# A change to a kernel

A Trainium2 kernel in raw Bass. Each change is traced through the code before it is run; then its result is given, and at the end why.

## The inputs

From the reference program:

~~~python
D_MODEL = 1024
BATCH = 1
SEQ = 512
DEPTH = 2
DEC_BATCH = 8
DEC_SEQ = 8
PAST_LEN = 4096
PAGE_SIZE = 128
EXPAND = 2
D_MIX = EXPAND * D_MODEL
HEAD_DIM = 64
H_A = D_MIX // (2 * HEAD_DIM)
H_B = D_MIX // (2 * HEAD_DIM)
H_KV_B = 2
R_B = H_B // H_KV_B
A_PATTERNS = ((128, 1), (512, 4), (2048, 16))
A_WINDOW = 2048
CMP_BLOCK = 32
CMP_HIDDEN = 128
SLC_BLOCK = 64
SLC_TOPN = 16
SLC_QBLOCK = 64
WIN_B = 512
WIN_QBLOCK = 128
C_DK = 128
C_DV = 128
H_C = D_MIX // C_DK
C_CHUNK = 64
N_EVEN = (DEPTH + 1) // 2
N_ODD = DEPTH // 2
ALPHA = (2 * DEPTH) ** 0.25
BETA = (8 * DEPTH) ** -0.25
SCALE = HEAD_DIM ** -0.5
LN_EPS = 1e-5
RMS_EPS = 1e-6
NEG = -1e30
FORCE = 1e4
AB_SIZES = (H_A * HEAD_DIM,) * 4 + (H_B * HEAD_DIM,) + (H_KV_B * HEAD_DIM,) * 6 + (H_B * HEAD_DIM, 3 * H_B)
AB_COLS = sum(AB_SIZES)
AB_OFFSETS = tuple(int(o) for o in np.cumsum(AB_SIZES)[:-1])
AB_VALUE_SLOTS = (2, 6, 8, 10)
kernel_name = 'hybrid_dilated_nsa_hgrn2_step'
~~~

The reference program's inputs, by name, type and shape:

~~~text
x_prompt: float32 [1, 512, 1024]
x_sample: float32 [8, 8, 1024]
cache_a_k: float32 [1, 8, 2048, 16, 64]
cache_a_v: float32 [1, 8, 2048, 16, 64]
cache_b_cmp_k: float32 [1, 320, 128, 2, 64]
cache_b_cmp_v: float32 [1, 320, 128, 2, 64]
cache_b_slc_k: float32 [1, 320, 128, 2, 64]
cache_b_slc_v: float32 [1, 320, 128, 2, 64]
cache_b_win_k: float32 [1, 8, 512, 2, 64]
cache_b_win_v: float32 [1, 8, 512, 2, 64]
state_c: float32 [1, 8, 16, 128, 128]
page_table: int32 [8, 32]
w_in_ab: float32 [1, 1024, 6960]
w_out_ab: float32 [1, 2048, 1024]
cmp_pe_k: float32 [1, 32, 64]
cmp_w1_k: float32 [1, 2048, 128]
cmp_w2_k: float32 [1, 128, 64]
cmp_pe_v: float32 [1, 32, 64]
cmp_w1_v: float32 [1, 2048, 128]
cmp_w2_v: float32 [1, 128, 64]
w_in_c: float32 [1, 1024, 8192]
c_norm_g: float32 [1, 2048]
w_out_c: float32 [1, 2048, 1024]
lb_param: float32 [2, 2048]
ln_g: float32 [2, 1024]
ln_b: float32 [2, 1024]
~~~

## The kernel

This version passes the check below. Parts that the changes do not touch are left out, as marked.

~~~python
from contextlib import ExitStack
import numpy as np
import concourse.bass as bass
from concourse import mybir
ALU = mybir.AluOpType
ACT = mybir.ActivationFunctionType
AX_X = mybir.AxisListType.X
F32 = mybir.dt.float32
I32 = mybir.dt.int32
U32 = mybir.dt.uint32
P = 128
D_MODEL = 1024
KD = D_MODEL // P
SEQ = 512
NB = 8
NT = 8
TS = NB * NT
TOK = SEQ + TS
TILES = SEQ // P
HD = 64
HA = 16
HB = 16
KVB = 2
RB = HB // KVB
PAST = 4096
PAGE = 128
WIN_A = 2048
WIN_B = 512
CB = 32
NBLK = PAST // CB
PBLK = SEQ // CB
NSEL = PAST // 64 + 1
CHID = 128
# ... lines 34 to 42 left out
QA, KA, VA, GA, QB = 0, 1024, 2048, 3072, 4096
KC, VC, KS, VS, KW, VW = 5120, 5248, 5376, 5504, 5632, 5760
GB, GL, AB_COLS = 5888, 6912, 6960
class Line:
    def __init__(self, eng, sem, start=0):
        self.eng, self.sem, self.start, self.steps = eng, sem, start, 0
# ... lines 49 to 52 left out
class Space:
# ... lines 54 to 65 left out
        for sem in Space.last.sems:
            sp.sem_clear(sem)
    def sb(self, name, shape, dt=F32):
        return self.stack.enter_context(self.nc.sbuf_tensor(f"{self.tag}_{name}", shape, dt))
    def bank(self, name, shape=(P, 512)):
        return self.stack.enter_context(self.nc.psum_tensor(f"{self.tag}_{name}", list(shape), F32))
    def sem(self, name):
        self.sems.append(self.sem_stack.enter_context(self.nc.semaphore(f"{self.tag}_{name}")))
        return self.sems[-1]
    def pool_dma_sem(self, name):
        return Space.kept.enter_context(self.nc.semaphore(f"{self.tag}_{name}"))
def turn_tokens(nc, rows, xT, ident, ident_in, page_loads, page_rows, ahead):
    with Space(nc, "t0") as s:
        x = s.sb("x", [P, TILES + 1, D_MODEL])
        turned = [s.bank(f"turned{b}", (P, 4, P)) for b in range(4)]
        x_ready = [s.sem(f"x_ready{m}") for m in range(TILES + 1)]
        turn_done, copied, ident_ready, pages_ready = (s.sem(n) for n in ("turn_done", "copied", "ident_ready", "pages_ready"))
        with nc.Block() as block:
            @block.sync
            def _(sp):
                sp.dma_start(ident[:, :], ident_in).then_inc(ident_ready, 16)
                for m, r in enumerate(rows):
                    sp.dma_start(x[0:r.shape[0], m, :], r).then_inc(x_ready[m], 16)
                for to, what, sem in ahead:
                    sp.dma_start(to, what).then_inc(sem, 16)
                for to, what in page_loads:
                    sp.dma_start(to, what, allow_slow_non_contiguous=True).then_inc(pages_ready, 16)
            @block.tensor
            def _(pe):
                pe.wait_ge(ident_ready, 16)
                for m, r in enumerate(rows):
                    n = r.shape[0]
                    pe.wait_ge(x_ready[m], 16)
                    for half in range(2):
                        t = 2 * m + half
                        if t >= 4:
                            pe.wait_ge(copied, t - 3)
                        for j in range(4):
                            k = 4 * half + j
                            last = nc.tensor.transpose(turned[t % 4][:, j, 0:n], x[0:n, m, k * P:(k + 1) * P],
                                                       ident[0:n, 0:n])
                        last.then_inc(turn_done, 1)
            @block.vector
            def _(dve):
                for m, r in enumerate(rows):
                    n = r.shape[0]
                    for half in range(2):
                        t = 2 * m + half
                        dve.wait_ge(turn_done, t + 1)
                        nc.vector.tensor_copy(xT[:, 4 * half:4 * half + 4, m * P:m * P + n],
                                              turned[t % 4][:, :, 0:n]).then_inc(copied, 1)
                idx, pages, per, rest = page_rows
                dve.wait_ge(pages_ready, 16 * len(page_loads))
                nc.vector.tensor_scalar(idx[:, :], pages[:, :], float(per), rest[:, 0:1], ALU.mult, ALU.add).then_inc(copied, 1)
                dve.wait_ge(copied, 2 * len(rows) + 1)
AB_UNITS = ([("b", KC, 408, 0, 0), ("b", KC + 408, 360, 0, 1)] + [("k", KA + 512 * i, 512, 0, i) for i in range(2)]
# ... lines 122 to 124 left out
def ab_loads(w_in, unit, w):
    wv = w_in.rearrange("e (k p) c -> p (e k) c", p=P)
    kind, c0, n, which, i = unit
    if kind in "qg" and which == 1:
        return [(w[:, k, :].rearrange("p (r g d) -> p r g d", g=KVB, d=HD)[:, :, g, :],
                 wv[:, k, c0 + 512 * g + P * i:c0 + 512 * g + P * i + P].rearrange("p (r d) -> p r d", d=HD)) for k in range(KD) for g in range(KVB)]
    if kind == "b" and i == 1:
        return [(w[:, :, 0:n], wv[:, :, c0:c0 + n]), (w[:, :, n:n + 48], wv[:, :, GL:GL + 48])]
    return [(w[:, :, 0:n], wv[:, :, c0:c0 + n])]
def project_ab(nc, xT, main, main_in, w_in, z, qT, gT, kv, kv_b, sgl, cmp_weights, pe_bias, pTc, vd, zs, ident, d, moved):
# ... lines 135 to 149 left out
        kind, c0, n, which, i = AB_UNITS[u]
# ... lines 151 to 160 left out
    stored = [Space.kept.enter_context(nc.semaphore(f"pab_stored{u}")) for u in range(2)]
# ... lines 162 to 165 left out
    n_published, n_moved = sum(len(x) for x in publish.values()), len(samples)
    published = Space.kept.enter_context(nc.semaphore("pab_published"))
    with Space(nc, "pab") as s:
# ... lines 169 to 173 left out
        w1 = gT[0][:, 0:4, :].rearrange("p a (b n) -> p (a b) n", n=CHID)
# ... lines 175 to 183 left out
        cw_in, cconst_in, w1_in = s.pool_dma_sem("cw_in"), s.pool_dma_sem("cconst_in"), s.pool_dma_sem("w1_in")
# ... lines 185 to 188 left out
        other_in, slot_in = s.sem("other_in"), [s.sem(f"slot_in{u}") for u in range(2)]
# ... lines 190 to 195 left out
        with nc.Block() as block:
            @block.sync
            def _(sp):
                def load(u):
                    sem = slot_in[u % 2] if u >= N_ROWS else (main_in, other_in)[u % 2]
                    for to, what in ab_loads(w_in, AB_UNITS[u], buffer(u)[0]):
                        sp.dma_start(to, what).then_inc(sem, 16)
# ... lines 203 to 213 left out
            def _(pe):
# ... lines 215 to 281 left out
                def rows(u):
# ... lines 283 to 385 left out
            def _(dve):
# ... lines 387 to 448 left out
                for n, (to, a, b) in enumerate(((T1[:, :, :], B12, B11), (T2[:, :, :], B22, T1[:, :, :]), (T4[:, :, :], B21, T2[:, :, :]), (B12, B22, B12))):
                    nc.vector.tensor_tensor(to, a, b, ALU.subtract).then_inc(tokens, 1)
                    dve.wait_ge(tokens, n + 1)
                line(nc.vector.memset(kc_p[:, :], 0.0))
                for u in range(NU):
                    (C11, C12, C21, C22), part, scale = places(u)
                    p0, d0 = PRODUCTS * u, DVE_READS * u
                    def add(out, bank, more):
                        nc.vector.scalar_tensor_tensor(out=out, in0=part(bank), scalar=scale, in1=more, op0=ALU.mult, op1=ALU.add).then_inc(dve_read, 1)
# ... lines 458 to 476 left out
            def _(pool):
                def load_first(u):
                    wa = cmp_weights[u][1]
                    pool.dma_start(w1, wa.rearrange("e (k p) n -> p (e k) n", p=P)).then_inc(w1_in, 16)
                def sum_of(to, a, b, op):
                    nc.gpsimd.tensor_tensor(to, a, b, op).then_inc(sums, 1)
                for u in range(NU):
# ... lines 484 to 508 left out
                    for name, src, c, n in publish.get(u - 1, ()):
                        pool.wait_ge(dve_read, DVE_READS * u)
                        pool.wait_ge(act_read, ACT_READS * u)
                        to = d[name].rearrange("e b (m p) h x -> p (e b m) (h x)", p=P)
                        pool.dma_start(to, src[:, :, c:c + n]).then_inc(published, 16)
    def move_rows(pool, n):
        if n == 0:
            rows_stored(pool)
        c, width, sample, rows = samples[n]
        out = d[f"out{sample}"].rearrange("e b t h d -> (e b) t (h d)")[:, rows - NT:rows, :]
        pool.dma_start(out, z[SEQ:TOK, c:c + width].rearrange("(b t) n -> b t n", t=NT)).then_inc(moved, 16)
    def all_moved(engine):
        engine.wait_ge(moved, 16 * n_moved)
    def all_published(engine):
        engine.wait_ge(published, 16 * n_published)
# ... lines 524 to 527 left out
class Norm:
    def __init__(self, nc, s, gain, bias, layer):
        self.nc = nc
        self.r = s.sb("r", [P, D_MODEL])
# ... lines 532 to 534 left out
        self.gain = s.sb("gain", [P, D_MODEL])
        self.bias = s.sb("bias", [P, D_MODEL])
# ... lines 537 to 539 left out
    def load(self, sp):
        sp.dma_start(self.gain[:, :], self.gain_row.broadcast_to([P, D_MODEL])).then_inc(self.gain_ready, 16)
        sp.dma_start(self.bias[:, :], self.bias_row.broadcast_to([P, D_MODEL])).then_inc(self.gain_ready, 16)
# ... lines 543 to 550 left out
        line(nc.vector.bn_aggr(self.mv[0:n, :], self.stats[0:n, :, :]))
        nc.vector.tensor_scalar(self.rstd[0:n, 0:1], self.mv[0:n, 1:2], LN_EPS, None, ALU.add).then_inc(self.var_ready, 1)
        dve.wait_ge(self.std_ready, m + 1)
        line(nc.vector.reciprocal(self.rstd[0:n, 0:1], self.rstd[0:n, 1:2]))
        line(nc.vector.tensor_scalar(self.r[0:n, :], self.r[0:n, :], self.mv[0:n, 0:1], self.rstd[0:n, 0:1],
                                     ALU.subtract, ALU.mult))
        line(nc.vector.tensor_tensor(self.r[0:n, :], self.r[0:n, :], self.gain[0:n, :], ALU.mult))
# ... lines 558 to 564 stand in the diff
    LAG, RING, TURNED, BEHIND = 3, 4, 4, 5
    ORDER = (1, 3, 0, 2)
    with Space(nc, "ap") as s:
        bias = [s.sb(f"bias{u}", [P, 2, SEQ]) for u in range(2)]
        kT_a = [s.sb(f"kTa{u}", [P, SEQ]) for u in range(2)]
        kT_b = {"S": s.sb("kTs", [P, SEQ]), "W": s.sb("kTw", [P, SEQ])}
        sc = [[s.sb(f"sc{u}{h}", [P, SEQ]) for h in range(2)] for u in range(RING)]
        pT = [s.sb(f"pT{u}", [P, 2 * SEQ]) for u in range(TURNED)]
        nmax, den, rden = (s.sb(n, [P, RING, 2]) for n in ("nmax", "den", "rden"))
# ... lines 574 to 594 left out
        def keys_of(u):
            kind, p, grp = UNITS[u]
# ... lines 597 to 602 left out
        with nc.Block() as block:
            @block.sync
            def _(sp):
                def store(grp):
                    sp.wait_ge(o_read, grp + 1)
                    sp.dma_start(out[grp], gT[grp // 8][:, grp % 8, :]).then_inc(stored, 16)
                for grp in range(16):
                    if grp >= 2:
                        sp.wait_ge(s_read, 8 * (grp - 1 if grp - 2 < 8 else 8 + 2 * (grp - 9)))
# ... lines 612 to 617 stand in the diff
                ahead(sp)
                for grp in range(12, 16):
                    store(grp)
            @block.tensor
            def _(pe):
                def scores(i):
                    u, m, cols = job(i)
                    kind, p, grp = UNITS[u]
                    if i % TILES == 0 and u in KEYS_OF:
                        pe.wait_ge(key_ready, n_keys[u])
                    for h in range(2):
# ... lines 629 to 631 left out
                        nc.tensor.matmul(bS[i % 2][h][:, 0:cols], qT[0 if kind == "A" else 1][r, p, m * P:(m + 1) * P],
                                         keys_of(u)[r, 0:cols], start=True, stop=True).then_inc(s_done, 1)
                def turn(i):
# ... lines 635 to 640 left out
                    for h in range(2):
                        for j in range(m + 1):
                            for half in range(2):
                                r, at = slice(HD * half, HD * half + HD), (h * (m + 1) + j) * HD
                                last = nc.tensor.transpose(bT[half][:, at:at + HD], sc[i % RING][h][r, j * P:(j + 1) * P], ident[r, r])
                                if h == 1 and j == m:
                                    last.then_inc(t_done[half], 1)
                def turn_keys(u):
                    kind, p, grp = UNITS[u]
# ... lines 650 to 659 left out
                def weigh(i):
                    u, m, cols = job(i)
                    kind, p, grp = UNITS[u]
# ... lines 663 to 665 left out
                    if i % TILES == 0:
                        if kind != "W" and grp >= 2:
                            pe.wait_ge(o_read, grp - 1)
# ... lines 669 to 692 left out
            def _(act):
                for i in STEPS:
# ... lines 695 to 701 left out
                    if 0 <= i < NJ:
                        u, m, cols = job(i)
                        for h in range(2):
                            act.wait_ge(s_read, 2 * i + h + 1)
                            at = sc[i % RING][h][:, 0:cols]
                            nc.scalar.activation(at, at, ACT.Exp, bias=nmax[:, i % RING, h:h + 1], scale=-1.0,
                                                 accum_out=den[:, i % RING, h:h + 1]).then_inc(exp_done, 1)
# ... lines 709 to 717 left out
            def _(dve):
                for i in STEPS:
                    if 0 <= i < NJ:
                        u, m, cols = job(i)
                        kind, p, grp = UNITS[u]
                        if i % TILES == 0 and kind != "W":
                            dve.wait_ge(bias_in[grp % 2], 16 * (grp // 2) + 16)
                        for h in range(2):
                            dve.wait_ge(s_done, 2 * i + h + 1)
                            if i >= RING and h == 0:
                                dve.wait_ge(t_done[0], place[i - RING] + 1)
                                dve.wait_ge(t_done[1], i - RING + 1)
                            nc.vector.tensor_tensor_reduce(out=sc[i % RING][h][:, 0:cols], in0=bS[i % 2][h][:, 0:cols],
                                                           in1=bias[grp % 2][:, h, SEQ - cols:SEQ], scale=-1.0, scalar=3e38,
                                                           op0=ALU.add, op1=ALU.min,
                                                           accum_out=nmax[:, i % RING, h:h + 1]).then_inc(s_read, 1)
                    if 0 <= i - 1 < NJ:
                        dve.wait_ge(exp_done, 2 * i)
                        if i - 1 >= RING:
                            dve.wait_ge(p_ready, 2 * (i - 1 - RING) + 2)
# ... lines 738 to 745 left out
                    if 0 <= i - BEHIND - 1 < NJ and (i - BEHIND - 1) % TILES == TILES - 1:
                        u = (i - BEHIND - 1) // TILES
                        kind, p, grp = UNITS[u]
# ... lines 749 to 754 left out
            def _(pool):
                for i in range(NJ):
                    u, m, cols = job(i)
                    kind, p, grp = UNITS[u]
# ... lines 759 to 770 left out
def merge_ahead(h, w_rows, ahead):
    return ([(ahead[:, k * D_MODEL:(k + 1) * D_MODEL], w_rows[k * P:(k + 1) * P, :]) for k in range(MERGE_W)]
            + [(ahead[:, MERGE_W * D_MODEL + k * SEQ:MERGE_W * D_MODEL + (k + 1) * SEQ], h[k]) for k in range(MERGE_H)])
MERGE_W, MERGE_H = 3, 2
def merge(nc, h, z, o_a, o_cmp, o_slc, o_win, x_prompt, x_sample, w_out, ln_g, ln_b, x1, x1T, ident, arena, ahead_in, rows_stored, loads, next_weights, kept_rows, kept_in):
    n, rows = TS, slice(SEQ, TOK)
    with Space(nc, "mab") as s:
        ahead = arena[0]
# ... lines 779 to 781 left out
        hT = [ahead[:, MERGE_W * D_MODEL + k * SEQ:MERGE_W * D_MODEL + (k + 1) * SEQ] if k < MERGE_H else hT_rest[:, k - MERGE_H, :] for k in range(16)]
        ins, gl = s.sb("ins", [n, 6, D_MODEL]), s.sb("gl", [n, 3, HB])
        sig, sgl = s.sb("sig", [n, 2, D_MODEL]), s.sb("sgl", [n, 3, HB])
# ... lines 785 to 795 left out
        with nc.Block() as block:
# ... lines 797 to 829 left out
            def _(act):
                act.wait_ge(in_ready, 16 * 7)
                nc.scalar.activation(sig[:, :, :], ins[:, 0:2, :], ACT.Sigmoid).then_inc(sig_ready, 1)
                nc.scalar.activation(sgl[:, :, :], gl[:, :, :], ACT.Sigmoid).then_inc(sig_ready, 1)
# ... lines 834 to 884 left out
            def _(pe):
# ... lines 886 to 908 left out
                for k in range(16):
# ... lines 910 to 913 left out
                    if k >= 12:
# ... lines 915 to 920 left out
                        for j in range(4):
                            c = (4 * (b % 2) + j) * P
                            last = nc.tensor.transpose(bank[:, j, 0:n], ins[:, 2 - b // 2, c:c + P], ident[0:n, 0:n])
# ... lines 924 to 939 left out
class Count:
    def __init__(self, start=0):
        self.start, self.n = start, 0
    def next(self):
        self.n += 1
        return self.start + self.n
# ... lines 946 to 958 stand in the diff
        q, k_new = (ring[NF][0:TS, i, :] for i in range(2))
        q_own = s.sb("q_own", [P, NB, NP, QUAD])
        kT_new = s.sb("kT_new", [P, NP, TS])
        kT = [s.sb(f"kT{u}", [P, NP, 2 * P]) for u in range(3)]
        sc = [s.sb(f"sc{u}", [P, KEYS]) for u in range(2)]
        pT, pT_new = s.sb("pT", [P, NK, P]), s.sb("pT_new", [NT, P])
        bias, own = s.sb("bias", [P, KEYS]), s.sb("own", [P, 4, HD])
        nmax3, nmax, den, rden = s.sb("nmax3", [P, 3]), s.sb("nmax", [P, 1]), s.sb("den", [P, 1]), s.sb("rden", [P, 1])
        wide = s.sb("wide", [P, 4, HD])
# ... lines 968 to 974 stand in the diff
            s.sem(n) for n in ("bias_ready", "zeroed", "scored", "s_read", "max_ready", "exp_done"))
        den_ready, weighed, o_read, wide_ready, on_ready = (s.sem(n) for n in ("den_ready", "weighed", "o_read", "wide_ready", "on_ready"))
        parts = [(0, n) for n in range(NF)]
# ... lines 978 to 983 stand in the diff
                both(engine, turned, key_fill(b, n, 1) + 1)
            else:
                engine.wait_ge(weighed, NF * b + n - NF + 1)
        def last_read(engine, slot):
            for i in (slot, slot + 1):
                freed(engine, max(at for at in range(len(parts)) if at % RING == i))
# ... lines 990 to 996 left out
        with nc.Block() as block:
            @block.sync
            def _(sp):
                def load(at):
                    b, n = parts[at]
                    slot, f = ring[at % RING], n % NF
                    big, last = (kc, kl) if n < NF else (vc, vl)
                    if at == NF:
                        both(sp, turned, 1)
                    if at >= RING:
                        freed(sp, at - RING)
                    if f < 4:
                        sp.dma_start(slot[:, :, :], big[b, :, 2 * f:2 * f + 2, :]).then_inc(slot_in[at % RING], 16)
                    else:
                        sp.dma_start(slot[:, :, :].rearrange("p r c -> p (r c)"), last[b, 96:128, 1, :, :]).then_inc(slot_in[at % RING], 16)
                def store(b):
                    sp.wait_ge(on_ready, b + 1)
# ... lines 1014 to 1022 stand in the diff
                    if b < NB:
                        if b >= 2:
                            sp.wait_ge(weighed, NF * (b - 1))
                        sp.dma_start(v_new[b % 2][:, :], z[SEQ + b * NT:SEQ + (b + 1) * NT, VA:VA + D_MODEL]).then_inc(new_in[b % 2], 16)
                    if b >= 4:
                        store(b - 4)
                for slot, w, arrived in next_weights:
                    last_read(sp, slot)
                    sp.dma_start(homes[slot // 2][0:HD, :].rearrange("d (c n) -> d c n", n=CHID),
                                 w.rearrange("e (c d) n -> d (e c) n", d=HD)).then_inc(arrived, 16)
                for slot, w, arrived in next_weights:
                    sp.wait_ge(arrived, 16)
                    sp.dma_start(homes[slot // 2][HD:P, :], homes[slot // 2][0:HD, :]).then_inc(arrived, 16)
# ... lines 1036 to 1038 left out
            def _(pool):
                for slot, rows, arrived in next_rows:
                    last_read(pool, slot)
                    pool.indirect_dma_start(homes[slot // 2], None, rows.rearrange("e n (s c) g d -> (e n s) (c g d)", c=CB),
                                            bass.IndirectOffsetOnAxis(ap=idx[:, 0:1], axis=0)).then_inc(arrived, 16)
            @block.tensor
            def _(pe):
# ... lines 1046 to 1049 left out
                def keys(b, f):
                    at = place[b, f]
                    pe.wait_ge(slot_in[at % RING], 16 * (at // RING) + 16)
# ... lines 1053 to 1061 left out
                def scores(b, f):
# ... lines 1063 to 1065 left out
                    for half in range(2):
                        for c in range(4):
                            j, rows = 2 * c + half, slice(QUAD * c, QUAD * (c + 1))
                            last = nc.tensor.matmul(bS[f // 2][rows, 2 * P * (f % 2):2 * P * (f % 2 + 1)], q_own[:, b, j, :],
                                                    kT[(NF * b + f) % 3][:, j, :], start=(half == 0), stop=(half == 1))
                    if f == NF - 1:
                        for half in range(2):
                            for c in range(4):
                                j, rows = 2 * c + half, slice(QUAD * c, QUAD * (c + 1))
# ... lines 1075 to 1077 left out
                def turn_weights(b):
                    pe.wait_ge(exp_done, b + 1)
                    for i in range(2):
# ... lines 1081 to 1087 left out
                        if i == 1:
                            for half in range(2):
                                r = slice(HD * half, HD * half + HD)
                                nc.tensor.transpose(pair[half][0:NT, 2 * HD:3 * HD], sc[b % 2][r, NK * P:KEYS], ident[r, r]).then_inc(turned[half], 1)
                def weigh(b):
# ... lines 1093 to 1096 left out
                    for c in range(4):
                        rows, cols = slice(QUAD * c, QUAD * (c + 1)), slice(4 * HD * c, 4 * HD * (c + 1))
                        nc.tensor.matmul(bO[rows, 0:4 * HD], pT_new[:, rows], v_new[b % 2][:, cols], start=True, stop=False)
                    for f in range(NF):
                        at = place[b, NF + f]
                        pe.wait_ge(slot_in[at % RING], 16 * (at // RING) + 16)
                        for t in range(2):
                            for c in range(4):
                                rows, cols = slice(QUAD * c, QUAD * (c + 1)), slice(4 * HD * c, 4 * HD * (c + 1))
# ... lines 1106 to 1108 left out
                pe.wait_ge(new_in_ring, 32)
# ... lines 1110 to 1125 left out
            def copy_key(eng, copy, half, b, f):
                for i in range(2):
                    n = key_fill(b, f, i)
                    eng.wait_ge(turned[half], n + 1)
                    if NF * b + f >= 3:
                        eng.wait_ge(scored, NF * b + f - 2)
                    to = kT[(NF * b + f) % 3][:, 4 * i:4 * i + 4, :].rearrange("p j (t h k) -> p j t h k", t=2, h=2)[:, :, :, half, :]
                    copy(to, bT[n % 2][half][:, :].rearrange("p (j t k) -> p j t k", j=4, t=2)).then_inc(copied[half], 1)
            def copy_weights(eng, copy, half, b):
                r = slice(HD * half, HD * half + HD)
                for i in range(2):
                    n = weight_fill(b, i)
                    eng.wait_ge(turned[half], n + 1)
                    if b >= 1:
                        eng.wait_ge(weighed, NF * b)
# ... lines 1141 to 1160 left out
            def _(dve):
# ... lines 1162 to 1182 left out
                for half in range(2):
                    for hh in range(2):
                        r, at = slice(HD * hh, HD * hh + HD), 2 * NT * half + NT * hh
                        to = q_own[r, :, :, at:at + NT].rearrange("p b (c s) t -> p b c s t", s=2)[:, :, :, half, :]
# ... lines 1187 to 1212 left out
def compress_sample(nc, z, pools, idx, weights, pe_bias, x, x_in, kc, vc, next_rows, first, first_in, qd, kT_new, loads, ident, w1, w1_in, x_first_in):
    NU, FILLS, EACH = 2 * NB, 4, 8
    pool_rows = [p.rearrange("e n (s c) g d -> (e n s) (c g d)", c=CB) for p in pools]
    with Space(nc, "cmp") as s:
        q = s.sb("q", [TS, RB, KVB, HD])
        k_old = s.sb("k_old", [TS, 2, P])
        xT = [s.sb(f"xT{u}", [P, CB, P]) for u in range(2)]
# ... lines 1220 to 1227 left out
        with nc.Block() as block:
# ... lines 1229 to 1257 left out
            def _(pe):
                def fill(i, f):
# ... lines 1260 to 1265 left out
                    rows = first[0] if i == 1 else x[u]
# ... lines 1267 to 1343 left out
            def _(dve):
# ... lines 1345 to 1354 left out
                def queries():
                    dve.wait_ge(setup, 1)
                    dve.wait_ge(zeroed, 1)
                    for g in range(KVB):
                        rows = slice(g * HD, (g + 1) * HD)
# ... lines 1360 to 1373 left out
def attend_sample_b(nc, z, pools, idx, win_k, win_v, first, first_in, second, kc, vc, qd, kT_new, consts, const_ready, o_cmp, o_slc, o_win, ident, ahead):
# ... lines 1375 to 1379 left out
    with Space(nc, "sb") as s:
        xk, xv = ([x, y] for x, y in zip(first, second))
        xwk, xwv = ([s.sb(f"{n}{u}", [P, 4, P]) for u in range(2)] for n in ("xwk", "xwv"))
        v_new = [s.sb(f"v_new{u}", [NT, 2, P]) for u in range(2)]
# ... lines 1384 to 1429 left out
        with nc.Block() as block:
            @block.sync
            def _(sp):
                def load(b):
                    u = b % 2
                    if b >= 2:
                        sp.wait_ge(o_done, b - 1)
                    sp.dma_start(xwk[u][:, :, :], wk[b]).then_inc(w_in[u], 16)
                    sp.dma_start(xwv[u][:, :, :], wv[b]).then_inc(w_in[u], 16)
                    for j, c in enumerate((VS, VW)):
                        sp.dma_start(v_new[u][:, j, :], z[SEQ + b * NT:SEQ + (b + 1) * NT, c:c + P]).then_inc(w_in[u], 16)
# ... lines 1441 to 1790 left out
def first_head(w_in, ahead):
    wv = w_in.rearrange("e (k p) (s c) -> p (e k) s c", p=P, s=4)
    to = ahead[:, :].rearrange("p (s k c) -> p s k c", s=4, k=KD)
    return [(to[:, at], wv[:, :, c, 0:P]) for c, at in enumerate((1, 2, 0, 3))]
def recurrence(nc, xT, w_in, consts, const_ready, state0, state_p, state_s, oT, ident, moves, arena, ahead_in, next_weights, next_rows, next_in, bR, spare, spare_free):
# ... lines 1796 to 1799 left out
    with Space(nc, "rec") as s:
# ... lines 1801 to 1830 left out
        rows = [s.sb(f"rows{u}", [P, 2 * P]) for u in range(2)]
# ... lines 1832 to 1837 left out
        stored, moved = s.pool_dma_sem("stored"), s.pool_dma_sem("moved")
# ... lines 1839 to 2379 left out
    def all_stored(sp):
        sp.wait_ge(stored, 32 * HC)
        sp.wait_ge(moved, 16 * 4 * NB)
# ... lines 2383 to 2467 left out
SCRATCH = {"z": (TOK, AB_COLS), "h": (16, P, SEQ), "x1": (TILES, P, D_MODEL)}
for _n in ("oA", "ocmp", "oslc", "owin"):
    SCRATCH[_n] = (TOK, D_MODEL)
def old_rows(d):
    pairs = []
    for src, dst, rows in ((d["cache_a_k"], d["out4"], WIN_A), (d["cache_a_v"], d["out5"], WIN_A),
                           (d["cache_b_win_k"], d["out16"], WIN_B), (d["cache_b_win_v"], d["out17"], WIN_B)):
        flat = "e b r h d -> (e b) r (h d)"
        pairs.append((dst.rearrange(flat)[:, 0:rows - NT], src.rearrange(flat)[:, NT:rows]))
    return pairs
def build(nc, d):
    with ExitStack() as top:
        Space.kept, Space.last = top, None
        def keep(stack, name, shape, dt=F32):
            return stack.enter_context(nc.sbuf_tensor(name, shape, dt))
        def sem(name):
            return top.enter_context(nc.semaphore(name))
        arena = [keep(top, f"arena{i}", [P, 4 * D_MODEL]) for i in range(3)]
        ahead = arena[0]
        ident = keep(top, "ident", [P, P])
        pe_bias = [keep(top, f"pe_bias{u}", [P, 1]) for u in range(2)]
        idx, pages = (keep(top, n, [P, NB], I32) for n in ("page_idx", "pages"))
        rest = keep(top, "place_in_page", [P, 1])
        per = PAGE // CB
        page_loads = [(pages[r:P:per, :], d["page_table"].rearrange("b j -> j b")) for r in range(per)] + [(rest[:, :], d["block_of_page"])]
        xp = d["x_prompt"].rearrange("b (m p) c -> (b m) p c", p=P)
        xp2, xs2 = d["x_prompt"].rearrange("b t c -> (b t) c"), d["x_sample"].rearrange("b t c -> (b t) c")
# ... lines 2495 to 2554 stand in the diff
        x1 = keep(top, "x1", [P, TILES + 1, D_MODEL])
        x1T = keep(top, "x1T", [P, KD, TOK])
        x1_kept = [sem(f"x1_kept{u}") for u in range(2)]
        def rows_stored(sp):
            a_stored(sp)
            b_stored(sp)
        def load_consts(sp):
            for to, what in rec_consts:
                sp.dma_start(to[:, :], what).then_inc(rec_const_ready, 16)
            sp.dma_start(lbp[:, :, :], d["lb_param"].rearrange("l (h p) -> p l h", p=P), allow_slow_non_contiguous=True).then_inc(rec_const_ready, 16)
            sp.dma_start(gain[:, :], d["c_norm_g"].rearrange("e (h p) -> p (e h)", p=P), allow_slow_non_contiguous=True).then_inc(rec_const_ready, 16)
        def load_head(sp):
            for to, what in first_head(d["w_in_c"], ahead):
                sp.dma_start(to, what).then_inc(rec_in, 16)
        out_rows = [a[:, k * D_MODEL:(k + 1) * D_MODEL] for a in arena[0:2] for k in range(4)]
        def load_out(sp, first, arrived):
            for k in range(first, first + 4):
                sp.dma_start(out_rows[k], d["w_out_c"].rearrange("e r c -> (e r) c")[k * P:(k + 1) * P, :]).then_inc(arrived, 16)
        merge(nc, d["h"], d["z"], d["oA"], d["ocmp"], d["oslc"], d["owin"], xp2, xs2, d["w_out_ab"], d["ln_g"], d["ln_b"], x1, x1T, ident,
              arena, merge_in, rows_stored, load_consts, load_head, d["x1"], x1_kept)
        oT = keep(top, "oT", [P, HC, TOK])
        three = [top.enter_context(nc.psum_tensor(f"three{i}", [P, 512], F32)) for i in range(3)]
        rec_stored = recurrence(nc, x1T, d["w_in_c"], [to for to, what in rec_consts] + [lbp, gain], rec_const_ready,
                                d["state_c"].rearrange("e b h k v -> (e b) h k v"),
                                d["out18"].rearrange("e b h k v -> (e b h) k v"), d["out19"].rearrange("e b h k v -> (e b) h k v"),
                                oT, ident, old_rows(d), arena, rec_in,
                                [lambda sp: load_out(sp, 0, out_in[0]), lambda sp: load_out(sp, 4, out_in[1])], out_rows, out_in, three, [x1[:, m, :] for m in range(TILES)], x1_kept)
# ... lines 2582 to 2635 left out
    for name, shape in SCRATCH.items():
        d[name] = nc.dram_tensor(f"scratch_{name}", shape, F32, kind="Internal").ap()
    for i, shape in enumerate(OUT_SHAPES):
# ... lines 2639 to 2642 left out
~~~

## The check

Each version is built for the chip and then run in the instruction-level simulator with its race detector on. The run must end, and the outputs must be finite and agree with the reference within bounds. A version can fail by a data race, a semaphore race, a deadlock, NaN or inf, wrong values, a read of memory that it has not written, or a refusal by the build. The simulator fills memory that was never written with NaN and refuses most reads of bytes that still belong to an earlier tile. The race detector takes semaphore waits and drains, with what follows from them, as order. Queue order serves between TensorE's matmuls and transposes, except in the row-tile case below; on another engine it does not order a compute instruction's write after an earlier compute instruction's read, whatever the distance. It also counts as data races, when nothing orders them, two engines on one PSUM bank and 32-partition quadrant, reads included; two matmuls from different row tiles of one tiling mode into one bank and quadrant; and two Pool instructions in which different Q7 cores both read or both write the same 16 partitions, the cores being counted from each operand's start partition. A wait on an engine's compute instruction covers its earlier compute instructions. Most reads of SBUF or PSUM bytes last written under another tensor's name are refused, padding included.

## Change 1, to the kernel above

~~~diff
--- before.py
+++ after.py
@@ -558,7 +558,7 @@
     def scalar(self, act, m, n):
         act.wait_ge(self.var_ready, m + 1)
         self.nc.scalar.activation(self.rstd[0:n, 1:2], self.rstd[0:n, 0:1], ACT.Sqrt).then_inc(self.std_ready, 1)
-def attend_prompt(nc, qT, gT, kv, kv_b, sgl, pTc, vd, ident, bias_p, out, n_moved, move_rows, all_moved, ahead):
+def attend_prompt(nc, qT, gT, kv, kv_b, sgl, pTc, vd, ident, bias_p, out, n_moved, move_rows, all_moved, early, ahead):
     UNITS = [("A", p, p) for p in range(8)] + [(kind, r, 8 + r) for r in range(RB) for kind in "SW"]
     NU, NJ = len(UNITS), TILES * len(UNITS)
     KEYS_OF = {u for u, (kind, p, grp) in enumerate(UNITS) if kind == "A" or p == 0}
@@ -612,6 +612,8 @@
                     sp.dma_start(bias[grp % 2][:, :, :], bias_p[grp]).then_inc(bias_in[grp % 2], 16)
                     if grp == 2:
                         s.clear_last(sp)
+                    if grp == 3:
+                        early(sp)
                     if grp >= 4:
                         store(grp - 4)
                 sp.wait_ge(pv_done, TILES * 8)
@@ -946,13 +948,13 @@
 def cache_parts(cache):
     return (cache.rearrange("e b (p r) h d -> (e b) p r (h d)", r=16),
             cache.rearrange("e b (a s q r) h d -> (e b) a s q (r h d)", s=2, q=4, r=2))
-def attend_sample_a(nc, z, cache_k, cache_v, o, on, ident, consts, arena, later, ring_in, new_in_ring, idx, next_rows, next_weights):
+def attend_sample_a(nc, z, cache_k, cache_v, o, on, ident, consts, arena, late, ring_in, late_in, new_in_ring, idx, next_rows, next_weights):
     NP, NF, NK, RING = HA // 2, 5, 10, 13
     KEYS = NK * P + NT
     QUAD = 4 * NT
     (kc, kl), (vc, vl) = cache_parts(cache_k), cache_parts(cache_v)
     with Space(nc, "sa") as s:
-        homes = [a[:, :] for a in arena] + [a[:, :, :].rearrange("p c k -> p (c k)") for a in later]
+        homes = [a[:, :] for a in arena] + [late[:, 4 * D_MODEL * u:4 * D_MODEL * (u + 1)] for u in range(2)]
         ring = [a[:, 2 * D_MODEL * i:2 * D_MODEL * (i + 1)].rearrange("p (r k) -> p r k", r=2) for a in homes for i in range(2)]
         ring += [s.sb(f"ring{i}", [P, 2, D_MODEL]) for i in range(10, RING)]
         v_new = [s.sb(f"v_new{u}", [NT, D_MODEL]) for u in range(2)]
@@ -968,7 +970,7 @@
         bT = [[s.bank(f"bT{w}{half}") for half in range(2)] for w in range(2)]
         bS = [s.bank(f"bS{i}") for i in range(3)]
         bO = s.bank("bO")
-        slot_in = ring_in + [s.sem(f"slot_in{i}") for i in range(NF, RING)]
+        slot_in = ring_in + [s.sem("slot_in5")] + late_in + [s.sem(f"slot_in{i}") for i in range(10, RING)]
         new_in, turned, copied = ([s.sem(f"{n}{u}") for u in range(2)] for n in ("new_in", "turned", "copied"))
         stored = [s.pool_dma_sem(f"stored{u}") for u in range(2)]
         bias_ready, zeroed, scored, s_read, max_ready, exp_done = (
@@ -978,6 +980,7 @@
         for b in range(1, NB + 1):
             parts += [(b, n) for n in range(NF - 1) if b < NB] + [(b - 1, NF + n) for n in range(NF)] + [(b, NF - 1) for _ in range(b < NB)]
         place = {part: at for at, part in enumerate(parts)}
+        there = [0, 1, 2, 3, 4, 6, 7, 8, 9]
         def freed(engine, at):
             b, n = parts[at]
             if n < NF:
@@ -1014,9 +1017,10 @@
                     sp.dma_start(o[SEQ + b * NT:SEQ + (b + 1) * NT, :].rearrange("t (h d) -> h t d", d=HD), on[b % 2][:, :]).then_inc(stored[b % 2], 16)
                 sp.dma_start(bias[:, :], consts["bias_a_s"]).then_inc(bias_ready, 16)
                 sp.dma_start(own[:, :, :].rearrange("p h d -> p (h d)"), consts["own_head"]).then_inc(bias_ready, 16)
+                load(10)
                 for b in range(NB + 1):
                     for at, part in enumerate(parts):
-                        if at >= NF and part in ([(b, n) for n in range(NF)] + [(b - 1, NF + n) for n in range(NF)]):
+                        if at not in there + [10] and part in ([(b, n) for n in range(NF)] + [(b - 1, NF + n) for n in range(NF)]):
                             load(at)
                     if b == 0:
                         s.clear_last(sp)
@@ -2495,60 +2499,66 @@
         x_rows = [xp[m] for m in range(TILES)] + [xs2]
         moved, w_first_in = sem("moved"), sem("w_first_in")
         cmp_weights = ((d["cmp_pe_k"], d["cmp_w1_k"], d["cmp_w2_k"]), (d["cmp_pe_v"], d["cmp_w1_v"], d["cmp_w2_v"]))
-        with ExitStack() as s:
-            hT = [keep(s, f"gT{i}", [P, 8, SEQ]) for i in range(2)]
-            kv = [a[:, :].rearrange("p (m c) -> p m c", m=TILES) for a in arena[0:2]]
-            qT = [arena[2][:, :].rearrange("p (g t) -> p g t", g=8), keep(s, "qT1", [P, 8, SEQ])]
-            kv_b = keep(s, "kv_b", [P, TILES, GB - KC + 3 * HB])
-            sgl = keep(s, "sgl", [P, TILES, 3 * HB])
-            pTc = [keep(s, f"pTc{g}", [P, SEQ]) for g in range(KVB)]
-            vd = keep(s, "vd", [P, KVB, P // PBLK, HD])
-            zs = [keep(s, f"zs{u}", [P, 256]) for u in range(2)]
-            with ExitStack() as s2:
-                xT, main = keep(s2, "xT", [P, KD, TOK]), keep(s2, "pab_w", [P, 7 * D_MODEL])
-                first_unit = [(to, what, w_first_in) for to, what in
-                              ab_loads(d["w_in_ab"], AB_UNITS[0], main[:, 0:4096].rearrange("p (k c) -> p k c", k=KD))]
-                turn_tokens(nc, x_rows, xT, ident, d["ident"], page_loads, (idx, pages, per, rest), first_unit)
-                n_moved, move_rows, all_moved, all_published, z_stored = project_ab(nc, xT, main, w_first_in, d["w_in_ab"], d["z"], qT, hT, kv, kv_b, sgl, cmp_weights, pe_bias, pTc, vd, zs,
-                                    ident, d, moved)
-            ring_in, new_in_ring = [sem(f"ring_in{i}") for i in range(5)], sem("new_in_ring")
-            def load_keys(sp):
-                all_published(sp)
-                z_stored(sp)
-                kc, kl = cache_parts(d["cache_a_k"])
-                slots = [a[:, 2 * D_MODEL * i:2 * D_MODEL * (i + 1)] for a in arena for i in range(2)]
-                for i, c in enumerate((QA, KA)):
-                    sp.dma_start(slots[5][0:TS, i * D_MODEL:(i + 1) * D_MODEL], d["z"][SEQ:TOK, c:c + D_MODEL]).then_inc(new_in_ring, 16)
-                for f in range(4):
-                    sp.dma_start(slots[f].rearrange("p (r c) -> p r c", r=2), kc[0, :, 2 * f:2 * f + 2, :]).then_inc(ring_in[f], 16)
-                sp.dma_start(slots[4], kl[0, 96:128, 1, :, :]).then_inc(ring_in[4], 16)
-            h_stored = attend_prompt(nc, qT, hT, kv, kv_b, sgl, pTc, vd, ident, d["bias_p"], d["h"], n_moved, move_rows, all_moved, load_keys)
-        w_out_ab = d["w_out_ab"].rearrange("e r c -> (e r) c")
-        merge_in, rec_in, rec_const_ready = (sem(n) for n in ("merge_ahead_in", "rec_w0_in", "rec_const_ready"))
-        out_in = [sem(f"out_ahead_in{i}") for i in range(2)]
-        with ExitStack() as s:
-            x_cmp = [arena[i][:, :].rearrange("p (c k) -> p c k", k=P) for i in (1, 0)]
-            first = [keep(s, f"first_{n}", [P, CB, P]) for n in "kv"]
-            w1 = [arena[2][:, :].rearrange("p (c n) -> p c n", n=CHID), first[1]]
-            w1_in, x_first_in = [sem(f"cmp_w1{u}_in") for u in range(2)], sem("cmp_x_first_in")
-            x_cmp_in = [sem(f"cmp_x{u}_in") for u in range(2)]
-            cmp_rows, slc_rows = (d["cache_b_cmp_k"], d["cache_b_cmp_v"]), (d["cache_b_slc_k"], d["cache_b_slc_v"])
-            on = [keep(s, f"oA_rows{u}", [P, HD]) for u in range(2)]
-            a_stored = attend_sample_a(nc, d["z"], d["cache_a_k"], d["cache_a_v"], d["oA"], on, ident, d, arena, first, ring_in, new_in_ring, idx,
-                                       ((2, cmp_rows[0], x_cmp_in[0]), (6, cmp_rows[1], x_first_in)), ((4, cmp_weights[0][1], w1_in[0]), (8, cmp_weights[1][1], w1_in[1])))
-            kc, vc = (keep(s, n, [P, NB, P]) for n in ("kc", "vc"))
-            first_in, sb_const_ready = [sem(f"first_{n}_in") for n in "kv"], sem("sb_const_ready")
-            qd, kT_new = keep(s, "qd", [P, NB, KVB, RB, NT]), keep(s, "kT_new", [P, 2, TS])
-            sb_consts = [(keep(s, f"sb_{n}", [P, d[n].shape[1]]), d[n]) for n in ("slc_base", "slc_slope", "slc_new", "bias_win_s", "group_sum")]
-            compress_sample(nc, d["z"], cmp_rows, idx, cmp_weights, pe_bias, x_cmp, x_cmp_in, kc, vc, slc_rows, first, first_in,
-                            qd, kT_new, [(to[:, :], what, sb_const_ready) for to, what in sb_consts], ident, w1, w1_in, x_first_in)
-            arena, ahead = arena[::-1], arena[2]
-            def load_merge(sp):
-                h_stored(sp)
-                for to, what in merge_ahead(d["h"], w_out_ab, ahead):
-                    sp.dma_start(to, what).then_inc(merge_in, 16)
-            b_stored = attend_sample_b(nc, d["z"], slc_rows, idx, d["cache_b_win_k"], d["cache_b_win_v"], first, first_in, x_cmp, kc, vc, qd, kT_new,
-                                       [to for to, what in sb_consts], sb_const_ready, d["ocmp"], d["oslc"], d["owin"], ident, load_merge)
+        with ExitStack() as until_merge:
+            late = keep(until_merge, "late", [P, 8 * D_MODEL])
+            first = [late[:, 4 * D_MODEL * u:4 * D_MODEL * (u + 1)].rearrange("p (c k) -> p c k", c=CB) for u in range(2)]
+            with ExitStack() as s:
+                hT = [keep(s, f"gT{i}", [P, 8, SEQ]) for i in range(2)]
+                kv = [a[:, :].rearrange("p (m c) -> p m c", m=TILES) for a in arena[0:2]]
+                qT = [arena[2][:, :].rearrange("p (g t) -> p g t", g=8), keep(s, "qT1", [P, 8, SEQ])]
+                kv_b = keep(s, "kv_b", [P, TILES, GB - KC + 3 * HB])
+                sgl = keep(s, "sgl", [P, TILES, 3 * HB])
+                pTc = [keep(s, f"pTc{g}", [P, SEQ]) for g in range(KVB)]
+                vd = keep(s, "vd", [P, KVB, P // PBLK, HD])
+                zs = [keep(s, f"zs{u}", [P, 256]) for u in range(2)]
+                with ExitStack() as s2:
+                    xT, main = keep(s2, "xT", [P, KD, TOK]), late[:, 0:7 * D_MODEL]
+                    first_unit = [(to, what, w_first_in) for to, what in
+                                  ab_loads(d["w_in_ab"], AB_UNITS[0], main[:, 0:4096].rearrange("p (k c) -> p k c", k=KD))]
+                    turn_tokens(nc, x_rows, xT, ident, d["ident"], page_loads, (idx, pages, per, rest), first_unit)
+                    n_moved, move_rows, all_moved, all_published, z_stored = project_ab(nc, xT, main, w_first_in, d["w_in_ab"], d["z"], qT, hT, kv, kv_b, sgl, cmp_weights, pe_bias, pTc, vd, zs,
+                                        ident, d, moved)
+                ring_in, late_in, new_in_ring = [sem(f"ring_in{i}") for i in range(5)], [sem(f"late_in{i}") for i in range(4)], sem("new_in_ring")
+                def load_late(sp):
+                    (kc, kl), (vc, vl) = cache_parts(d["cache_a_k"]), cache_parts(d["cache_a_v"])
+                    for i, rows in enumerate([kc[1, :, 2 * f:2 * f + 2, :] for f in (1, 2, 3)] + [vc[0, :, 0:2, :]]):
+                        sp.dma_start(late[:, 2 * D_MODEL * i:2 * D_MODEL * (i + 1)].rearrange("p (r c) -> p r c", r=2), rows).then_inc(late_in[i], 16)
+                def load_keys(sp):
+                    all_published(sp)
+                    z_stored(sp)
+                    kc, kl = cache_parts(d["cache_a_k"])
+                    slots = [a[:, 2 * D_MODEL * i:2 * D_MODEL * (i + 1)] for a in arena for i in range(2)]
+                    for i, c in enumerate((QA, KA)):
+                        sp.dma_start(slots[5][0:TS, i * D_MODEL:(i + 1) * D_MODEL], d["z"][SEQ:TOK, c:c + D_MODEL]).then_inc(new_in_ring, 16)
+                    for f in range(4):
+                        sp.dma_start(slots[f].rearrange("p (r c) -> p r c", r=2), kc[0, :, 2 * f:2 * f + 2, :]).then_inc(ring_in[f], 16)
+                    sp.dma_start(slots[4], kl[0, 96:128, 1, :, :]).then_inc(ring_in[4], 16)
+                h_stored = attend_prompt(nc, qT, hT, kv, kv_b, sgl, pTc, vd, ident, d["bias_p"], d["h"], n_moved, move_rows, all_moved, load_late, load_keys)
+            w_out_ab = d["w_out_ab"].rearrange("e r c -> (e r) c")
+            merge_in, rec_in, rec_const_ready = (sem(n) for n in ("merge_ahead_in", "rec_w0_in", "rec_const_ready"))
+            out_in = [sem(f"out_ahead_in{i}") for i in range(2)]
+            with ExitStack() as s:
+                x_cmp = [arena[i][:, :].rearrange("p (c k) -> p c k", k=P) for i in (1, 0)]
+                w1 = [arena[2][:, :].rearrange("p (c n) -> p c n", n=CHID), first[1]]
+                w1_in, x_first_in = [sem(f"cmp_w1{u}_in") for u in range(2)], sem("cmp_x_first_in")
+                x_cmp_in = [sem(f"cmp_x{u}_in") for u in range(2)]
+                cmp_rows, slc_rows = (d["cache_b_cmp_k"], d["cache_b_cmp_v"]), (d["cache_b_slc_k"], d["cache_b_slc_v"])
+                on = [keep(s, f"oA_rows{u}", [P, HD]) for u in range(2)]
+                a_stored = attend_sample_a(nc, d["z"], d["cache_a_k"], d["cache_a_v"], d["oA"], on, ident, d, arena, late, ring_in, late_in, new_in_ring, idx,
+                                           ((2, cmp_rows[0], x_cmp_in[0]), (6, cmp_rows[1], x_first_in)), ((4, cmp_weights[0][1], w1_in[0]), (8, cmp_weights[1][1], w1_in[1])))
+                kc, vc = (keep(s, n, [P, NB, P]) for n in ("kc", "vc"))
+                first_in, sb_const_ready = [sem(f"first_{n}_in") for n in "kv"], sem("sb_const_ready")
+                qd, kT_new = keep(s, "qd", [P, NB, KVB, RB, NT]), keep(s, "kT_new", [P, 2, TS])
+                sb_consts = [(keep(s, f"sb_{n}", [P, d[n].shape[1]]), d[n]) for n in ("slc_base", "slc_slope", "slc_new", "bias_win_s", "group_sum")]
+                compress_sample(nc, d["z"], cmp_rows, idx, cmp_weights, pe_bias, x_cmp, x_cmp_in, kc, vc, slc_rows, first, first_in,
+                                qd, kT_new, [(to[:, :], what, sb_const_ready) for to, what in sb_consts], ident, w1, w1_in, x_first_in)
+                arena, ahead = arena[::-1], arena[2]
+                def load_merge(sp):
+                    h_stored(sp)
+                    for to, what in merge_ahead(d["h"], w_out_ab, ahead):
+                        sp.dma_start(to, what).then_inc(merge_in, 16)
+                b_stored = attend_sample_b(nc, d["z"], slc_rows, idx, d["cache_b_win_k"], d["cache_b_win_v"], first, first_in, x_cmp, kc, vc, qd, kT_new,
+                                           [to for to, what in sb_consts], sb_const_ready, d["ocmp"], d["oslc"], d["owin"], ident, load_merge)
         rec_consts = [(keep(top, "scan_on", [P, TOK]), d["scan_on"]), (keep(top, "pair_all", [P, SEQ], I32), d["pair_all"]),
                       (keep(top, "pair_own", [TS, TS], I32), d["pair_own"][0:TS, 0:TS]), (keep(top, "row_own", [TS, NB // 2]), d["row_own"])]
         lbp, gain = keep(top, "lbp", [P, 2, HC]), keep(top, "norm_gain", [P, HC])
~~~

### Trace

1. The diff, in order.
- `attend_prompt` gains a parameter `early`, called on the sync queue at `grp == 3`, after `clear_last` at group 2.
- `attend_sample_a` takes `late` and `late_in`. `homes[3]` and `homes[4]` become the two 4096-column halves of `late`.
- `slot_in` becomes `ring_in + slot_in5 + late_in + slot_in10..12`.
- `there` lists the parts that are loaded elsewhere.
- `load(10)` moves before the loop, and the loop condition changes to `at not in there + [10]`.
- In `build`, `late` [P, 8192] lives until the merge. `main` is its first 7168 columns and `first` is two rearranged views of it. There are four new semaphores `late_in`, and `load_late` fills four ring slots.

2. Do the preloaded rows match the parts? `parts` starts with (0,0) to (0,4) at 0..4. The trip b=1 appends (1,0) to (1,3) at 5..8, (0,5) to (0,9) at 9..13, and (1,4) at 14. So at 6, 7, 8 are keys of sample 1 with f=1, 2, 3, and at 9 is (0,5), the value part with f=0.
`load_late` enumerates `kc[1, :, 2 * f:2 * f + 2, :] for f in (1, 2, 3)` and then `vc[0, :, 0:2, :]`. These are exactly what `load` would have issued.

3. Do the bytes match the slots? `ring` takes two halves of each home, so slot 6 is `homes[3]` columns 0..2047, which is `late[:, 0:2048]`. Slot 7 is 2048..4095, slot 8 is 4096..6143 and slot 9 is 6144..8191. `load_late` writes `late[:, 2 * D_MODEL * i:...]` for i=0..3, the same ranges, also in an r=2 view. Each slot is written in full.

4. Semaphore indices: 5 + 1 + 4 + 3 = 13 = RING, so `late_in[i]` is `slot_in[6 + i]`. The consumer for at=6 waits `16 * (6 // 13) + 16` = 16, which is one DMA. The next use of slot 6 is at=19, with wait 32, whose DMA is issued after `freed(sp, 6)`. Only one DMA of a slot is in flight at a time. The `late_in` semaphores come from `top`, so `clear_last`, which iterates over `Space.last.sems`, does not clear them. `ring_in` has the same lifetime.

5. Is every part loaded exactly once? At b=0 the candidates are (0,n), at 0..4, all in `there`. At b=1 they are (1,n), at 5, 6, 7, 8, 14, and (0,5..9), at 9..13. The loop now issues 5, 11, 12, 13, 14; 6..9 come from `load_late` and 10 from the early call. At b=2 the parts lie above 14, with no exclusions, and so on to b=8, which takes only (7,5..9). Nothing is missing or doubled. Part 5 still waits `both(sp, turned, 1)`, because slot 5 first holds the new queries and keys. Part 13 still waits for part 0.

6. Can `load(10)` stall or touch wrong bytes? at=10 is (0,6), so f=1, the source is `vc[0, :, 2:4, :]` and the slot is `ring10`. It is neither NF nor at least RING, so it has no wait and no new cycle. Its semaphore belongs to the new space, and clearing the last space's semaphores leaves it alone. PE waits 16 for it; the next use, at=23, waits 32.

7. Is `late` free at group 3? Earlier readers of `main` are the projection's operand readers. At `grp == 3` the sync engine has passed `sp.wait_ge(s_read, 8 * (grp - 1 ...))`, which is 16. `s_read` is raised by DVE after `dve.wait_ge(s_done, ...)`, and `s_done` by matmuls later on PE than every projection matmul. The Trainium skill, in "TensorE: Matmul & The Clock Gate", says that matmuls complete in program order, so PE's reads are finished, and DVE's earlier instructions are covered by `s_read`. A Pool sum of weights feeds PE, which must wait for it; its exact lines are left out. DMA loads into `main` were waited on before PE read them. This closes for the printed consumers.

8. Does anything else write `late` between group 3 and the sample attention? `load_keys` writes only `arena` slots. The `ap` space allocates while `late` is held, so its tensors cannot overlap it. Closed.

9. Names. `main`, ring slots 6..9, `first` and `w1[1]` are all views of the one tensor `late`. The compress loads into slots 6 and 8 write `homes[3]` and `homes[4]`, each 4096 columns, the size of `first[0]` and `first[1]`. The reads in `compress_sample` and `attend_sample_b` then see bytes written under the same name. `ring10` now lies on other old bytes, but its DMA covers it whole before PE reads it.

10. Do the views remain legal where handles stood? `first[0] if i == 1 else x[u]` and `zip(first, second)` already mix `first` with arena views of the same shape. `indirect_dma_start(homes[slot // 2], ...)` gets a two-dimensional [P, 4096] view, as before. `main[:, 0:4096]` is a slice of a view, as used elsewhere.

11. The shift in layout. If space is reused from the bottom, `first` formerly lay on the bytes of `gT`. Now `gT` follows `late`, and in the sample phase `on`, `ring10..12` and `v_new` fall there. `gT` is the source of the stores `out[grp]`, whose semaphore is waited on through `h_stored` only in `load_merge`. Could `load(10)` or the `v_new` load overwrite a store's source?
In the old layout the DMAs into slots 6..9 hit these same bytes, from the same queue, with no printed wait on `stored` between. What orders them is in left-out lines: the block's exit, the space's exit or the tail of `attend_prompt`. Being before entry to the new space, any of these would cover `load(10)` too. Only an ordering placed inside `clear_last` would separate the cases, since `load(10)` comes before it. The printed part of that function only clears semaphores. The residue is a risk, not a finding.

12. Engine reads of those bytes: the old queue also issues the `bias` and `own` DMAs and `clear_last` with no wait at the head of the space. The clear at b=0 has no wait before it, so the engines must meet before it; that mechanism is left out.

13. Space in `attend_prompt`, which now carries `late`, in bytes per partition. Arena 49152, ident 512, small ones about 80, late 32768, gT 32768, qT1 16384, kv_b 13056, sgl 768, pTc 4096, vd 4096, zs 2048: 155728.
The printed `ap` tensors: bias 8192, kT_a 4096, kT_b 4096, sc 16384, pT 16384, three small 96: 49248. The sum is 204976. "SBUF — State Buffer" in the Trainium skill gives about 208 KiB usable, leaving about 7,900 for lines 574 to 594, which are left out. This is tight but not exceeded by printed lines.

14. Space in `project_ab`: 155728 plus xT 18432 is 174160, leaving about 38,700 for the `pab` space, whose tensors are left out. Growth there is 4096. In the sample phases `late` replaces two `first` tensors of the same total, so their totals are unchanged. Four semaphores now live to the end instead of inside one space; the full count cannot be formed.

15. Weighing. Indices, slots, counts, names and the reuse of `main` all close. The riskiest new access is `load_late` writing over the projection's weights, closed by `sp.wait_ge(s_read, 16)` through `s_done`. The remaining doubts are space in `attend_prompt` and `project_ab`, ranked first since a refusal would come at build, and then in-flight stores from `gT` under the shifted layout. Neither is shown to fail, so a pass is forecast.

Verdict before the run: it passes the check (chance of passing: 75 in 100).

### Result

The version failed with a data race.

~~~text
RaceCondition: Single-core race (core 0)
WRITE(sa_v_new0) without proper synchronization with prior op READ(gT1) that updates ap_stored to 224, but this WRITE only waited on ap_stored >= 176. Both are SDMA packets (numbered per (queue, engine) ring, over the whole run, in the order their producers registered them): prior is packets on HWDGE queue of SP (qSPDynamicHW) engines 0,1,2,3,4,5,6,7,8,9,10,11,12,13,14,15 (#255 on engine 0); current is packets on HWDGE queue of SP (qSPDynamicHW) engines 0,1,2,3,4,5,6,7 (#261 on engine 0): the two DMAs spray these bytes over their engines differently (or the simulator does not know which engine [cut]
Prior Instruction I-2809 :  SP DMACopy wait:S[ap_o_read]>=14 out=[dt.float32@scratch_h_set+851968:[[512, 128], [1, 512]]] in=[dt.float32@gT1_set+2560:[[4096, 128], [1, 512]]] queue=qSPDynamicHW mode=Copy oob_is_err=True cce_op=AluOpType.bypass single_packet=False ant_dge_precooked=True  update:S[ap_stored]+=16
Current Instruction I-7444 :  SP DMACopy out=[dt.float32@sa_v_new0_set:[[1024, 8], [1, 1024]]] in=[dt.float32@scratch_z_set+3565568:[[6960, 8], [1, 1024]]] queue=qSPDynamicHW mode=Copy oob_is_err=True cce_op=AluOpType.bypass single_packet=False ant_dge_precooked=True  update:S[sa_new_in0]+=16
  F
~~~

## Trying a fix

Step 11 raised this risk but left it open. `ap_stored` 224 is the fourteenth store, group 13, reading `gT1` from column 2560; the SP queue had only waited for 176, eleven stores. In the sample phase `late` (32768 bytes) now lies below the old `gT` bytes, set off by `late = keep(until_merge, ...)`. Past `on` (512) and three ring slots (24576), `v_new[0]` likely starts at 25088, over `gT1` columns 2176 to 3199, groups 12 to 14; `v_new[1]` reaches 14 and 15. A 128-partition load can follow the store in each ring. This one has 8 partitions on engines 0 to 7; the message is cut after the differing spray. A repair must await all sixteen stores. `h_stored(sp)` after `load(10)` covers both `v_new` loads and later spaces; its `load_merge` call comes too late.

~~~diff
--- before.py
+++ after.py
@@ -949,5 +949,5 @@
     return (cache.rearrange("e b (p r) h d -> (e b) p r (h d)", r=16),
             cache.rearrange("e b (a s q r) h d -> (e b) a s q (r h d)", s=2, q=4, r=2))
-def attend_sample_a(nc, z, cache_k, cache_v, o, on, ident, consts, arena, late, ring_in, late_in, new_in_ring, idx, next_rows, next_weights):
+def attend_sample_a(nc, z, cache_k, cache_v, o, on, ident, consts, arena, late, ring_in, late_in, new_in_ring, h_stored, idx, next_rows, next_weights):
     NP, NF, NK, RING = HA // 2, 5, 10, 13
     KEYS = NK * P + NT
@@ -1019,4 +1019,5 @@
                 sp.dma_start(own[:, :, :].rearrange("p h d -> p (h d)"), consts["own_head"]).then_inc(bias_ready, 16)
                 load(10)
+                h_stored(sp)
                 for b in range(NB + 1):
                     for at, part in enumerate(parts):
@@ -2545,5 +2546,5 @@
                 cmp_rows, slc_rows = (d["cache_b_cmp_k"], d["cache_b_cmp_v"]), (d["cache_b_slc_k"], d["cache_b_slc_v"])
                 on = [keep(s, f"oA_rows{u}", [P, HD]) for u in range(2)]
-                a_stored = attend_sample_a(nc, d["z"], d["cache_a_k"], d["cache_a_v"], d["oA"], on, ident, d, arena, late, ring_in, late_in, new_in_ring, idx,
+                a_stored = attend_sample_a(nc, d["z"], d["cache_a_k"], d["cache_a_v"], d["oA"], on, ident, d, arena, late, ring_in, late_in, new_in_ring, h_stored, idx,
                                            ((2, cmp_rows[0], x_cmp_in[0]), (6, cmp_rows[1], x_first_in)), ((4, cmp_weights[0][1], w1_in[0]), (8, cmp_weights[1][1], w1_in[1])))
                 kc, vc = (keep(s, n, [P, NB, P]) for n in ("kc", "vc"))
~~~

The wait for all stores now precedes both `v_new` loads, so no store still reads `gT1` when they write. The stores were issued earlier on the same queue, so no cycle arises. `load(10)` stays ahead; by the layout it touches only groups 0 to 4, within the 176 already waited for. `ap_stored` must survive the clears, as `load_merge` already needs. No memory or semaphore is added. A second race from the shifted layout may still be hidden, which is the main doubt. Chance of passing: 84 in 100.

The patched version passed the check.

The pass confirms that waiting through `h_stored(sp)` removes the race; nothing was run on a chip. That it awaits all sixteen stores rests on left-out lines. "A repair must await all sixteen stores" is too strong: by the assumed packing the b=0 load overlaps groups 12 to 14 and the b=1 load into `v_new[1]` reaches group 15, but tensors placed elsewhere need no wait. The patch cures the fault, giving up overlap of the later sync loads with the last stores; `load(10)` stays ahead.

## Why change 1 failed

By the DMA page of the Trainium skill, without a completion wait a later write follows an earlier read only within one queue of one engine; nothing else orders DMAs across engines. Before the change, if tensors are packed in order, `first` lay on the bytes of `gT` and `v_new[0]` on those of `kv_b`, clear of the stores' source. `v_new[0]` has not moved: `late`, held below `gT`, pushed `gT` up by 32768 bytes, so that `gT1` now lies under it. A chip could be harmed too: rows of `h` could receive V data.

The trace in hindsight. Step 11 went wrong. It raised the right question, "Could `load(10)` or the `v_new` load overwrite a store's source?", then discounted it by analogy: the old loads into slots 6..9 hit the same bytes, so one unseen wait must cover both. It never asked how the two loads differ in shape.

The old loads span 128 partitions, as the stores do, so sharing the stores' rings likely protected them with no semaphore. `v_new` is `[NT, D_MODEL]`, eight partitions, and its loads do not have that protection.

The sums were available from `hT`, `on`, `ring` and `v_new`. So was the missing wait: before the patched version, the printed code called `h_stored(sp)` only in `load_merge`, well after these loads, while groups 12 to 15 are stored last. The step carried its argument through only for `load(10)` and gave `v_new` no byte range. The byte totals of step 13 recount correctly.

To carry over. When a change moves SBUF tensors, be it the source of DMA stores that may still be in flight or the tensors written after it, compute the byte ranges of both. For each overlap, check for a completion wait, or that completion follows from other waits or drains, or that both DMAs use the same queue and put each partition on the same engine, which serves only a write after a read.
